# RWKV-7 half: per-head centred values, known right-hand-side terms issued a chunk early, and shared PSUM for the state and output products

A Trainium2 kernel in Tile, reviewed for correctness before it was run.

## The reference

~~~python
import jax, jax.numpy as jnp
from jax import lax
import numpy as np
D_MODEL = 2048
BATCH = 1
SEQ = 256
DEPTH = 1
CHUNK = 64
Q_BLOCK = 128
SB_HEAD_DIM = 128
SB_WIDTH = D_MODEL // 4
SB_HEADS = SB_WIDTH // SB_HEAD_DIM
FOX_HEAD_DIM = 128
FOX_WIDTH = D_MODEL // 4
FOX_HEADS = FOX_WIDTH // FOX_HEAD_DIM
RWKV_HEAD_DIM = 64
RWKV_WIDTH = D_MODEL // 2
RWKV_HEADS = RWKV_WIDTH // RWKV_HEAD_DIM
DECAY_LORA = 64
AAA_LORA = 64
GATE_LORA = 160
RWKV_IN = 3 * RWKV_WIDTH + DECAY_LORA + AAA_LORA + GATE_LORA
N_BRANCHES = 3
N_IN = 3 * SB_WIDTH + 3 * FOX_WIDTH + FOX_HEADS + RWKV_IN + N_BRANCHES * D_MODEL
D_FF = 4 * D_MODEL
RMS_EPS = 1e-6
RWKV_GN_EPS = 64e-5
kernel_name = 'hybrid_sb_fox_rwkv7_block'
def _split(x, sizes):
    points = np.cumsum(sizes)[:-1].tolist()
    return jnp.split(x, points, axis=-1)
def _rms_norm(x, gain):
    xf = x.astype(jnp.float32)
    y = xf * lax.rsqrt(jnp.mean(xf * xf, axis=-1, keepdims=True) + RMS_EPS)
    return (y * gain.astype(jnp.float32)).astype(x.dtype)
def _heads(x, n_heads):
    b, s, _ = x.shape
    return x.reshape(b, s, n_heads, -1).transpose(0, 2, 1, 3)
def _merge_heads(x):
    b, h, s, d = x.shape
    return x.transpose(0, 2, 1, 3).reshape(b, s, h * d)
def _query_blocks(x):
    b, h, s = x.shape[:3]
    x = x.reshape((b, h, s // Q_BLOCK, Q_BLOCK) + x.shape[3:])
    return jnp.moveaxis(x, 2, 0)
def _unblock(o):
    nb, b, h, qb, d = o.shape
    return o.transpose(1, 2, 0, 3, 4).reshape(b, h, nb * qb, d)
def stick_breaking_attention(q, k, v):
    s, d = q.shape[2], q.shape[3]
    scale = d ** -0.5
    kpos = jnp.arange(s)
    def block(args):
        qb, start = args
        z = jnp.einsum('bhqd,bhkd->bhqk', qb, k).astype(jnp.float32) * scale
        qpos = start + jnp.arange(Q_BLOCK)
        strict = kpos[None, :] < qpos[:, None]
        log_beta = jax.nn.log_sigmoid(z)
        log_rest = jnp.where(strict, jax.nn.log_sigmoid(-z), 0.0)
        between = lax.cumsum(log_rest, axis=3, reverse=True) - log_rest
        a = jnp.where(strict, jnp.exp(log_beta + between), 0.0)
        return jnp.einsum('bhqk,bhkd->bhqd', a.astype(v.dtype), v)
    starts = jnp.arange(s // Q_BLOCK, dtype=jnp.int32) * Q_BLOCK
    return _unblock(lax.map(block, (_query_blocks(q), starts)))
def forgetting_attention(q, k, v, log_f):
    s, d = q.shape[2], q.shape[3]
    scale = d ** -0.5
    kpos = jnp.arange(s)
    c = lax.cumsum(log_f.astype(jnp.float32), axis=2)
    def block(args):
        qb, cb, start = args
        z = jnp.einsum('bhqd,bhkd->bhqk', qb, k).astype(jnp.float32) * scale
        z = z + (cb[..., :, None] - c[..., None, :])
        qpos = start + jnp.arange(Q_BLOCK)
        causal = kpos[None, :] <= qpos[:, None]
        p = jax.nn.softmax(jnp.where(causal, z, -jnp.inf), axis=-1)
        return jnp.einsum('bhqk,bhkd->bhqd', p.astype(v.dtype), v)
    starts = jnp.arange(s // Q_BLOCK, dtype=jnp.int32) * Q_BLOCK
    return _unblock(lax.map(block, (_query_blocks(q), _query_blocks(c), starts)))
def rwkv7_time_mix(z, mu, w0, w_up, a0, a_up, g_up, k_k, k_a, r_k, ln_w, ln_b):
    b, s, _ = z.shape
    h, n = RWKV_HEADS, RWKV_HEAD_DIM
    z_prev = jnp.pad(z[:, :-1], ((0, 0), (1, 0), (0, 0)))
    z = z + (z_prev - z) * mu
    r, k, v, wd, ad, gd = _split(z, (RWKV_WIDTH,) * 3 + (DECAY_LORA, AAA_LORA, GATE_LORA))
    w_log = -jax.nn.softplus(-(w0 + jnp.tanh(wd) @ w_up)) - 0.5
    a = jax.nn.sigmoid(a0 + ad @ a_up)
    g = jax.nn.sigmoid(gd) @ g_up
    kk_raw = k * k_k
    k = k * (1 + (a - 1) * k_a)
    def per_head(t):
        return t.reshape(b, s, h, n).astype(jnp.float32)
    r_h, k_h, v_h, a_h, kk = map(per_head, (r, k, v, a, kk_raw))
    kk = kk / jnp.maximum(jnp.sqrt(jnp.sum(kk * kk, axis=-1, keepdims=True)), 1e-12)
    decay = jnp.exp(-jnp.exp(per_head(w_log)))
    def time_major(t):
        return t.transpose(1, 0, 2, 3).reshape(s // CHUNK, CHUNK, b, h, n)
    inputs = tuple(time_major(t) for t in (r_h, decay, k_h, v_h, kk, kk * a_h))
    def frame(state, inp):
        r_t, w_t, k_t, v_t, kk_t, kka_t = inp
        sa = jnp.einsum('bhvk,bhk->bhv', state, kk_t)
        state = (state * w_t[:, :, None, :] - sa[..., None] * kka_t[:, :, None, :]
                 + v_t[..., None] * k_t[:, :, None, :])
        return state, jnp.einsum('bhvk,bhk->bhv', state, r_t)
    def chunk(state, inp):
        return lax.scan(frame, state, inp)
    _, y = lax.scan(chunk, jnp.zeros((b, h, n, n), jnp.float32), inputs)
    y = y.reshape(s, b, h, n).transpose(1, 0, 2, 3)
    mean = jnp.mean(y, axis=-1, keepdims=True)
    var = jnp.mean(jnp.square(y - mean), axis=-1, keepdims=True)
    y = ((y - mean) * lax.rsqrt(var + RWKV_GN_EPS) * ln_w.astype(jnp.float32).reshape(h, n)
         + ln_b.astype(jnp.float32).reshape(h, n))
    y = y + jnp.sum(r_h * k_h * r_k.astype(jnp.float32), axis=-1, keepdims=True) * v_h
    return y.reshape(b, s, RWKV_WIDTH).astype(z.dtype) * g
def hybrid_mixer(u, w_in, b_forget, rwkv_mu, rwkv_w0, rwkv_w_up, rwkv_a0, rwkv_a_up, rwkv_g_up,
                 rwkv_k_k, rwkv_k_a, rwkv_r_k, rwkv_ln_w, rwkv_ln_b,
                 w_branch_a, w_branch_b, w_branch_c, w_out):
    proj = u @ w_in
    sb, fox, rw, gates = _split(proj, (3 * SB_WIDTH, 3 * FOX_WIDTH + FOX_HEADS, RWKV_IN,
                                       N_BRANCHES * D_MODEL))
    q_a, k_a, v_a = _split(sb, (SB_WIDTH,) * 3)
    y_a = _merge_heads(stick_breaking_attention(_heads(q_a, SB_HEADS), _heads(k_a, SB_HEADS),
                                                _heads(v_a, SB_HEADS)))
    q_b, k_b, v_b, f_b = _split(fox, (FOX_WIDTH,) * 3 + (FOX_HEADS,))
    log_f = jax.nn.log_sigmoid((f_b + b_forget).astype(jnp.float32)).transpose(0, 2, 1)
    y_b = _merge_heads(forgetting_attention(_heads(q_b, FOX_HEADS), _heads(k_b, FOX_HEADS),
                                            _heads(v_b, FOX_HEADS), log_f))
    y_c = rwkv7_time_mix(rw, rwkv_mu, rwkv_w0, rwkv_w_up, rwkv_a0, rwkv_a_up, rwkv_g_up,
                         rwkv_k_k, rwkv_k_a, rwkv_r_k, rwkv_ln_w, rwkv_ln_b)
    g_a, g_b, g_c = _split(jax.nn.sigmoid(gates), (D_MODEL,) * 3)
    m = g_a * (y_a @ w_branch_a) + g_b * (y_b @ w_branch_b) + g_c * (y_c @ w_branch_c)
    return m @ w_out
def setup_inputs(seed: int = 0) -> dict:
    key = jax.random.key(seed)
    ks = jax.random.split(key, 24)
    L, D = DEPTH, D_MODEL
    def nrm(k, shape, scale):
        return jax.random.normal(k, shape, jnp.float32) * scale
    return {
        'x': nrm(ks[0], (BATCH, SEQ, D), 1.0),
        'norm_mix_pre': 1.0 + nrm(ks[1], (L, D), 0.05),
        'norm_mix_post': 1.0 + nrm(ks[2], (L, D), 0.05),
        'norm_mlp_pre': 1.0 + nrm(ks[3], (L, D), 0.05),
        'norm_mlp_post': 1.0 + nrm(ks[4], (L, D), 0.05),
        'w_in': nrm(ks[5], (L, D, N_IN), D ** -0.5),
        'b_forget': 1.0 + nrm(ks[6], (L, FOX_HEADS), 0.5),
        'rwkv_mu': jax.random.uniform(ks[7], (L, RWKV_IN), jnp.float32),
        'rwkv_w0': nrm(ks[8], (L, RWKV_WIDTH), 0.5),
        'rwkv_w_up': nrm(ks[9], (L, DECAY_LORA, RWKV_WIDTH), 0.5 * DECAY_LORA ** -0.5),
        'rwkv_a0': nrm(ks[10], (L, RWKV_WIDTH), 0.1),
        'rwkv_a_up': nrm(ks[11], (L, AAA_LORA, RWKV_WIDTH), 0.5 * AAA_LORA ** -0.5),
        'rwkv_g_up': nrm(ks[12], (L, GATE_LORA, RWKV_WIDTH), GATE_LORA ** -0.5),
        'rwkv_k_k': 0.85 + nrm(ks[13], (L, RWKV_WIDTH), 0.05),
        'rwkv_k_a': 1.0 + nrm(ks[14], (L, RWKV_WIDTH), 0.05),
        'rwkv_r_k': nrm(ks[15], (L, RWKV_HEADS, RWKV_HEAD_DIM), 0.1),
        'rwkv_ln_w': 1.0 + nrm(ks[16], (L, RWKV_WIDTH), 0.05),
        'rwkv_ln_b': nrm(ks[17], (L, RWKV_WIDTH), 0.01),
        'w_branch_a': nrm(ks[18], (L, SB_WIDTH, D), SB_WIDTH ** -0.5),
        'w_branch_b': nrm(ks[19], (L, FOX_WIDTH, D), FOX_WIDTH ** -0.5),
        'w_branch_c': nrm(ks[20], (L, RWKV_WIDTH, D), RWKV_WIDTH ** -0.5),
        'w_out': nrm(ks[21], (L, D, D), D ** -0.5),
        'w_mlp_up': nrm(ks[22], (L, D, D_FF), D ** -0.5),
        'w_mlp_down': nrm(ks[23], (L, D_FF, D), D_FF ** -0.5),
    }
def reference(x, norm_mix_pre, norm_mix_post, norm_mlp_pre, norm_mlp_post, w_in, b_forget,
              rwkv_mu, rwkv_w0, rwkv_w_up, rwkv_a0, rwkv_a_up, rwkv_g_up, rwkv_k_k, rwkv_k_a,
              rwkv_r_k, rwkv_ln_w, rwkv_ln_b, w_branch_a, w_branch_b, w_branch_c, w_out,
              w_mlp_up, w_mlp_down):
    for l in range(DEPTH):
        u = _rms_norm(x, norm_mix_pre[l])
        mix = hybrid_mixer(u, w_in[l], b_forget[l], rwkv_mu[l], rwkv_w0[l], rwkv_w_up[l],
                           rwkv_a0[l], rwkv_a_up[l], rwkv_g_up[l], rwkv_k_k[l], rwkv_k_a[l],
                           rwkv_r_k[l], rwkv_ln_w[l], rwkv_ln_b[l], w_branch_a[l], w_branch_b[l],
                           w_branch_c[l], w_out[l])
        x = x + _rms_norm(mix, norm_mix_post[l])
        hdn = jnp.square(jax.nn.relu(_rms_norm(x, norm_mlp_pre[l]) @ w_mlp_up[l]))
        x = x + _rms_norm(hdn @ w_mlp_down[l], norm_mlp_post[l])
    return x
_drawn_inputs = setup_inputs
def setup_inputs(seed=0):
    import zlib
    import numpy as np
    out = dict(_drawn_inputs(seed))
    spreads = {}
    factors = {'rwkv_k_k': 52.361, 'rwkv_ln_w': 2.799, 'rwkv_ln_b': 25.048}
    for name, (base, spread) in spreads.items():
        noise = np.random.default_rng([zlib.crc32(name.encode()), seed]).standard_normal(out[name].shape)
        drawn = base * np.exp(spread * noise) if base else spread * noise
        out[name] = __import__('jax').numpy.asarray(drawn.astype(out[name].dtype))
    for name, factor in factors.items():
        out[name] = (out[name] * factor).astype(out[name].dtype)
    return out
~~~

## The kernel before

This version passed the check below.

Parts that the change does not touch are left out, as marked.

~~~python
import math
from contextlib import ExitStack
import numpy as np
import concourse.bass as bass
import concourse.tile as tile
from concourse import mybir
from concourse._compat import with_exitstack
F32 = mybir.dt.float32
F32R = mybir.dt.float32r
AF = mybir.ActivationFunctionType
ALU = mybir.AluOpType
AX = mybir.AxisListType
PSUM = bass.MemoryType.PSUM
T = 256
D = 2048
KT = 16
AHEAD = 1
SETTLE = 2.6
US = 0.227
HALF = 1024
EPS = 1e-6
CE = -0.5 * math.exp(-0.5)
GN_EPS = 64e-5
ATT_SCALE = 128.0 ** -0.5
PC = {}
# ... lines 26 to 30 left out
NPAR = _c
MU_R, MU_K, MU_V, MU_X, MU_Y, MU_Z = 0, 8, 16, 24, 25, 26
CC = {}
# ... lines 34 to 38 left out
NCON = _c
@with_exitstack
def hybrid_block(ctx, tc, xt, x, gains, params, consts, lora, gup, wst, out):
    nc = tc.nc
    V, A, G, PE = nc.vector, nc.scalar, nc.gpsimd, nc.tensor
    cpool = ctx.enter_context(tc.tile_pool(name="cpool", bufs=1))
    wpool = ctx.enter_context(tc.tile_pool(name="wpool", bufs=1))
    pkpool = ctx.enter_context(tc.tile_pool(name="pkpool", bufs=1))
    tpool = ctx.enter_context(tc.tile_pool(name="tpool", bufs=1))
    pg = ctx.enter_context(tc.tile_pool(name="pg", bufs=1, space=PSUM))
    pm = ctx.enter_context(tc.tile_pool(name="pm", bufs=1, space=PSUM))
    dp = ctx.enter_context(tc.tile_pool(name="dp", bufs=1, space=bass.MemoryType.DRAM))
# ... lines 51 to 54 left out
    def gps():
        return pg.tile([128, 512], F32, tag="gps", name=nm("gps"), bufs=4)
    def mps():
        return pm.tile([128, 512], F32, tag="mps", name=nm("mps"), bufs=4)
    def pk():
        return pkpool.tile([128, 512], F32R, tag="pk", name=nm("pk"), bufs=24)
    def tmp(n=T):
        return tpool.tile([128, T], F32, tag="tmp", name=nm("tmp"), bufs=3)
    ident = cpool.tile([128, 128], F32, name="ident")
    par = cpool.tile([128, NPAR], F32, name="par")
# ... lines 65 to 99 left out
    def finish(key=None):
        while threads if key is None else key not in done:
            clock[0] += US
            tick(0.0)
# ... lines 104 to 107 left out
    def wraw(n=None):
        raw = wpool.tile([128, HALF], F32, tag="raw", name=nm("raw"), bufs=3)
# ... lines 110 to 112 left out
    def wsplit(raw):
        hi = wpool.tile([128, HALF], F32R, tag="whi", name=nm("whi"), bufs=3)
        lo = wpool.tile([128, HALF], F32R, tag="wlo", name=nm("wlo"), bufs=3)
# ... lines 116 to 118 left out
    def wnext():
        while len(wq) < 1 + AHEAD and (order or wpos[0] < wst.shape[0]):
            wsplit(wraw(order.pop(0) if order else None))
            if side:
                side.pop(0)()
        return wq.pop(0)
    def gemm(ps, hi, lo, pks, first, last, tick=lambda us: None):
        n = len(pks)
        for i in range(n - 1 if last else n):
            PE.matmul(ps, hi[:, i * 128:i * 128 + 128], pks[i], start=first and i == 0, stop=False)
            if i % 2:
                tick(2 * US)
        for i in range(n):
            PE.matmul(ps[:, 0:T], lo[:, i * 128:i * 128 + 128], pks[i][:, 0:T], start=False, stop=False)
            if i % 4 == 3:
                tick(2 * US)
        if last:
            PE.matmul(ps, hi[:, (n - 1) * 128:n * 128], pks[n - 1], start=False, stop=True)
    def unit(pks):
        ps = gps()
# ... lines 139 to 142 left out
    def tok(pks, lag=1):
# ... lines 144 to 146 left out
        def prod(hl, k0, tt):
            for w, parts in ((hl[0], (0, T)), (hl[1], (0,))):
                for k in (k0, k0 + 1):
                    for part in parts:
                        c = part + tt * 128
                        PE.matmul(ps[tt], pks[k][:, c:c + 128], w[:, (k - k0) * 512:(k - k0) * 512 + 512],
                                  start=k == 0 and part == 0 and w is hl[0], stop=w is hl[1] and k == n - 1)
                    if k == k0 + 1 or w is hl[0]:
                        tick(2 * US)
        for k0 in range(0, n, 2):
# ... lines 157 to 161 left out
            for w, parts in ((hl[0], (0, T)), (hl[1], (0,))):
                for k in (k0, k0 + 1):
                    for tt in range(2):
                        for part in parts:
                            c = part + tt * 128
                            PE.matmul(ps[tt], pks[k][:, c:c + 128], w[:, (k - k0) * 512:(k - k0) * 512 + 512],
                                      start=k == 0 and part == 0 and w is hl[0], stop=False)
                        tick(len(parts) * US)
        yield ps[0]
# ... lines 171 to 194 left out
    rp = p1.enter_context(tc.tile_pool(name="rp", bufs=1))
    con = rp.tile([128, NCON - 128], F32, name="con")
    def g1(w=T):
        return rp.tile([128, T], F32, tag="g1", name=nm("g1"), bufs=20)
    dum = cpool.tile([128, 1], F32, name="dum")
    G.memset(dum, 0.0)
    A.activation(dum, dum, AF.Tanh)
    X0 = rp.tile([128, KT, T], F32, tag="SC", name="x0", bufs=1)
    A6 = rp.tile([128, 6, T], F32, tag="b6", name="a6", bufs=1)
# ... lines 204 to 210 left out
    cst = cpool.tile([128, 4], F32, name="cst")
    for i, v in enumerate((CE, GN_EPS, -0.5)):
        G.memset(cst[:, i:i + 1], v)
    omu = cpool.tile([128, 27], F32, name="omu")
    wah = cpool.tile([128, 24], F32, name="wah")
    oka = cpool.tile([128, 8], F32, name="oka")
# ... lines 217 to 220 left out
    def xsplit(k):
        if k < 8:
            u = rp.tile([128, 512], F32R, tag="BK", name=nm("xpk"), bufs=8)
        elif k < 12:
            if k % 2 == 0:
                xt2.append(rp.tile([128, 2, 512], F32R, tag="XT", name=nm("xpk"), bufs=2))
            u = xt2[-1][:, k % 2, :]
        elif k == 12:
            u = rp.tile([128, 512], F32R, tag="At", name=nm("xpk"), bufs=2)
# ... lines 230 to 232 left out
        xpk.append(u)
    def first(n):
        wsplit(raws.pop(n) if n in raws else wraw(n))
        return wq.pop()
    qb = [gps() for _ in range(3)]
    for h in range(2):
        w = {}
        for k in range(8 * h, 8 * h + 8):
            xsplit(k)
            i = k - 8 * h
            if i in (0, 3, 5):
                j = len(w)
                w[j] = first(2 * j + h)
                for i2 in range(i):
                    PE.matmul(qb[j], w[j][0][:, i2 * 128:i2 * 128 + 128], xpk[8 * h + i2], start=h == i2 == 0, stop=False)
            for j in w:
                PE.matmul(qb[j], w[j][0][:, i * 128:i * 128 + 128], xpk[k], start=h == i == 0, stop=False)
        for j in w:
            for i in range(8):
                PE.matmul(qb[j][:, 0:T], w[j][1][:, i * 128:i * 128 + 128], xpk[8 * h + i][:, 0:T], start=False,
                          stop=h == 1 and i == 7)
    wpos[0] = 6
    rstd = rp.tile([128, T], F32, tag="kkr", name="rstd1", bufs=1)
    def norm():
        for i in range(8):
# ... lines 258 to 260 left out
            else:
                b = 2 + 2 * (i % 2)
                A.activation(A6[:, b:b + 2, :], xf, AF.Square)
                V.tensor_tensor(A6[:, 0:2, :], A6[:, 0:2, :], A6[:, b:b + 2, :], ALU.add)
        ps = mps()
        for i in range(2):
            PE.matmul(ps[:, 0:T], C("ones"), A6[:, i, :], start=i == 0, stop=i == 1)
# ... lines 268 to 287 left out
    side.extend(lambda k=k: normed(k) for k in range(10, KT))
    done["sbq"], done["sbk"] = qk[:4], qk[4:]
    def sb_mix():
        yield "sb"
        q, k, v = done["sbq"], done["sbk"], done["sbv"]
        W = rp.tile([128, 16 * 256], F32, tag="SC", name="sbt", bufs=1)
        z, t = (W[:, 1536 * i:1536 * i + 1536].rearrange("p (a b) -> p a b", a=4) for i in range(2))
        m0 = rp.tile([128, 4, 384], F32, tag="b6", name="sbm", bufs=1)
        zh, zl = [], []
        for h in range(4):
            ps = mps()
            PE.matmul(ps[:, 0:256], k[h][:, 0:128], q[h], start=True, stop=True)
            PE.matmul(ps[:, 256:384], k[h][:, 128:256], q[h][:, 128:256], start=True, stop=True)
# ... lines 301 to 309 left out
        tri = rp.tile([128, 2, 128], F32R, tag="At", name="tri", bufs=2)
# ... lines 311 to 320 left out
        zh = rp.tile([128, 4, 384], F32R, tag="b6", name="sbh", bufs=1)
        zl = [rp.tile([128, 2, 384], F32R, tag="XT", name="sbl", bufs=2) for _ in range(2)]
# ... lines 323 to 327 left out
        for hp in range(2):
            ps = mps()
            hs = slice(2 * hp, 2 * hp + 2)
            for i in range(2):
                for n, zp in enumerate((zh[:, hs], zl[hp])):
                    PE.matmul(ps[:, i * 256:i * 256 + 256], tri[:, 0], zp[:, i, 0:256], start=i == n == 0, stop=False)
            for n, zp in enumerate((zh[:, hs], zl[hp])):
                PE.matmul(ps.rearrange("p (a b) -> p a b", a=2)[:, :, 128:256], tri[:, 1], zp[:, :, 256:384],
                          start=False, stop=n == 1)
            V.tensor_tensor(t[:, hs, 0:256], ps.rearrange("p (a b) -> p a b", a=2),
                            t[:, 2 * hp:2 * hp + 2, 0:256], ALU.add)
            if hp == 0:
                yield 4.0
        ps = mps()
        PE.matmul(ps.rearrange("p (a b) -> p a b", a=4), tri[:, 0], zh[:, :, 256:384], start=True, stop=False)
        for hp in range(2):
            PE.matmul(ps[:, 256 * hp:256 * hp + 256].rearrange("p (a b) -> p a b", a=2), tri[:, 0],
                      zl[hp][:, :, 256:384], start=False, stop=hp == 1)
        V.tensor_tensor(t[:, :, 256:384], ps.rearrange("p (a b) -> p a b", a=4), t[:, :, 256:384], ALU.add)
        yield 3.0
# ... lines 348 to 355 left out
        for h in range(4):
            ps = mps()
            PE.matmul(ps[:, 0:256], v[0][:, h * 128:h * 128 + 128], t[:, h, 0:256], start=True, stop=False)
            PE.matmul(ps[:, 128:256], v[1][:, h * 128:h * 128 + 128], t[:, h, 256:384], start=False, stop=True)
            y = pk()
            split(ps[:, 0:256], y)
            out.append(y)
            if h % 2:
                yield 2.5
        done["ya"] = out
    def fox_mix():
        yield "fox"
        q, k, v, f = done["foxq"], done["foxk"], done["foxv"], done["zz"]
        R = slice(32, 36)
        W = rp.tile([128, 16 * 256], F32, tag="SC", name="foxt", bufs=1)
        F6 = rp.tile([128, 6, T], F32, tag="b6", name="foxf", bufs=1)
# ... lines 372 to 383 left out
        lh, ll, pick = (rp.tile([128, T], F32R, tag=tag, name=nm("lf"), bufs=1)[R] for tag in ("lw", "tha", "kkr"))
# ... lines 385 to 387 left out
        yield 9.0
        ps = mps()
        for tt in range(2):
            PE.matmul(ps[:, tt * 4:tt * 4 + 4], lf[:, tt * 128:tt * 128 + 128], C("ident", R, 32, 36),
                      start=True, stop=True)
        sm = cpool.tile([128, 40], F32, name="foxsm")
        ct, mx, nm_, su, ri = (sm[:, 8 * i:8 * i + 8] for i in range(5))
        V.tensor_copy(ct, ps[:, 0:8])
        for hp in range(2):
            ps = mps()
            for i in range(2):
                for part in (lh, ll):
# ... lines 400 to 404 left out
        for h in range(4):
            ps = mps()
            PE.matmul(ps[:, 0:128], q[h][:, 0:128], k[h][:, 0:128], start=True, stop=True)
            PE.matmul(ps[:, 128:384], q[h][:, 128:256], k[h], start=True, stop=True)
# ... lines 409 to 431 left out
        for h in range(4):
            ps = mps()
            for i in range(3):
                PE.transpose(ps[:, i * 128:i * 128 + 128], w[:, h, i * 128:i * 128 + 128], C("ident"))
# ... lines 436 to 438 left out
        for h in range(4):
            ps = mps()
            PE.matmul(ps[:, 0:256], v[0][:, h * 128:h * 128 + 128], pT[:, h, 0:256], start=True, stop=False)
            PE.matmul(ps[:, 128:256], v[1][:, h * 128:h * 128 + 128], pT[:, h, 256:384], start=False, stop=True)
            y = pk()
            split(ps[:, 0:256], y)
            out.append(y)
            if h % 2:
                yield 2.5
        done["yb"] = out
    def shift(ps, i, dst, n=128):
        b, t = tmp(), tmp()
        zp = rp.tile([128, T + 1], F32, tag="zp", name=nm("zp"), bufs=2)
# ... lines 452 to 457 left out
    bones = rp.tile([128, 128], F32R, name="bones")
    syh, syl, z3 = (rp.tile([128, T], F32R, name=n) for n in ("syh", "syl", "z3"))
    def rwkv_lora():
        yield "lora"
        xl, sy, zz = done["zx"], done["zy"], done["zz"]
        lows = rp.tile([128, 4, T], F32R, tag="m", name="lows", bufs=4)
        A.activation(xl[0:64], xl[0:64], AF.Tanh)
# ... lines 465 to 471 left out
        xal = rp.tile([128, T], F32R, tag="zy", name="xal", bufs=1)
# ... lines 473 to 481 left out
        zl = tpool.tile([128, T], F32R, tag="tmp", name=nm("tmp"), bufs=3)
# ... lines 483 to 486 left out
        A.activation(z3[64:96], zl[0:32].bitcast(F32), AF.Copy)
        done["low"] = ((lows[:, 0], lows[:, 2]), (lows[:, 1], xal), lows[:, 3].rearrange("p (a b) -> p a b", a=2))
        yield 2.0
    def rwkv_half(hf):
        PR = range(4 * hf, 4 * hf + 4)
        xw, xa, wl = done["low"]
        kn, kx = {}, {}
        B6 = rp.tile([128, 6, T], F32, tag="b6", name=nm("b6"), bufs=1)
        rin = [B6[:, i, :] for i in range(4)]
        lor = {}
        def lora_load(p):
            if p in PR:
                lor[p] = rp.tile([128, 2, 128], F32, tag="lor", name=nm("lor"), bufs=1)
                for r in (0, 64):
                    nc.scalar.dma_start(out=lor[p][r:r + 64], in_=lora.rearrange("(s r) c -> r s c", s=2)
                                        [:, :, p * 128:p * 128 + 128])
        def lora_split(p):
            if p in PR:
                raw = lor[p]
                A.activation(wl, raw, AF.Copy)
                for i, r in enumerate((slice(64, 128), slice(0, 64))):
                    V.tensor_tensor(wl[r, i], raw[r, i], wl[r, i].bitcast(F32), ALU.subtract)
        lora_load(PR[0])
        for i, p in enumerate(PR):
            yield f"k{p}"
            kx[p] = done[f"k{p}"]
            A.activation(rin[i], kx[p], AF.Square, scale=P("kk", p))
        sq, sqh = [], []
        for i2 in range(2):
            s = B6[:, 2 * i2:2 * i2 + 2, :]
            hl = [rp.tile([128, 2, T], F32R, tag="BK", name=nm("sqh"), bufs=8) for _ in range(2)]
            A.activation(hl[0], s, AF.Copy)
            V.tensor_tensor(hl[1], s, hl[0].bitcast(F32), ALU.subtract)
            sqh.append(hl)
        yield 3.8
        for i2 in range(2):
            ri = B6[:, 2 * i2:2 * i2 + 2, :]
            ps = mps()
            for n, part in enumerate(sqh[i2]):
                PE.matmul(ps.rearrange("p (a b) -> p a b", a=2), bones, part, start=n == 0, stop=n == 1)
            sq.append(rp.tile([128, 2, T], F32, tag="At", name=nm("sq"), bufs=2))
            V.tensor_scalar(sq[i2], ps.rearrange("p (a b) -> p a b", a=2), 1e-24, None, ALU.max)
        for i2 in range(2):
            A.activation(B6[:, 2 * i2:2 * i2 + 2, :], sq[i2], AF.Ln, scale=float(2.0 ** 20))
        for i2 in range(2):
            ri = B6[:, 2 * i2:2 * i2 + 2, :]
            A.activation(ri, ri, AF.Exp, scale=-0.5)
        yield 4.5
        sc = B6[:, 4:6, :]
        for i2 in range(2):
            ri = B6[:, 2 * i2:2 * i2 + 2, :]
            V.tensor_scalar(ri, ri, 1024.0, None, ALU.mult)
            V.tensor_tensor(sc, ri, ri, ALU.mult)
            yield 2.0
            V.tensor_tensor(sc, sc, sq[i2], ALU.mult)
            V.tensor_scalar(sc, sc, -0.5, 1.5, ALU.mult, ALU.add)
            V.tensor_tensor(ri, ri, sc, ALU.mult)
            yield 3.0
        SC = rp.tile([128, 32, 128], F32, tag="SC", name=nm("SC"), bufs=1)
        At, Bt, Kt, bon = {}, {}, {}, {}
        lora_split(PR[0])
        ecol = rp.tile([128, 4, 4], F32, tag="ecol", name=nm("ecol"), bufs=2)
        for i, p in enumerate(PR):
            ps = mps()
            ps2 = mps()
            for j, (q, x2) in enumerate(((ps, xw), (ps2, xa))):
                for n in range(2):
                    PE.matmul(q[:, 0:T], wl[:, j], x2[n], start=n == 0, stop=n == 1)
            lora_load(p + 1)
            lw = rp.tile([128, T], F32, tag="lw", name=nm("lw"), bufs=1)
            c = rp.tile([128, T], F32, tag="kkr", name=nm("cs"), bufs=1)
            th = rp.tile([128, T], F32, tag="tha", name=nm("tha"), bufs=1)
            ep = rp.tile([128, 4, 65], F32, tag="ep", name=nm("ep"), bufs=1)
# ... lines 560 to 573 left out
            kn[p] = rp.tile([128, T], F32, tag="kkr", name=nm("kkr"), bufs=1)
            V.scalar_tensor_tensor(kn[p], kx[p], P("kk", p), rin[i], ALU.mult, ALU.mult)
            V.scalar_tensor_tensor(th, th, 1.0, em, ALU.add, ALU.mult)
            At[p] = rp.tile([128, 4, 128], F32, tag="At", name=nm("At"), bufs=2)
            Bt[p] = rp.tile([128, 4, 128], F32, tag="BK", name=nm("Bt"), bufs=8)
            kn4 = kn[p].rearrange("p (c t) -> p c t", c=4)
            G.tensor_tensor(Bt[p][:, :, 0:64], kn4, ep[:, :, 0:64], ALU.mult)
            V.scalar_tensor_tensor(At[p][:, :, 0:64], kn4, -0.5, th.rearrange("p (c t) -> p c t", c=4),
                                   ALU.mult, ALU.mult)
# ... lines 583 to 585 left out
            yield f"r{p}"
            r = done[f"r{p}"]
            G.tensor_tensor(Bt[p][:, :, 64:128], r.rearrange("p (c t) -> p c t", c=4), ep[:, :, 1:65], ALU.mult)
            V.scalar_tensor_tensor(kp, r, P("rk", p), kp, ALU.mult, ALU.mult)
            kph = rp.tile([128, T], F32R, tag="lw", name=nm("kph"), bufs=1)
            kpl = rp.tile([128, T], F32R, tag="tha", name=nm("kpl"), bufs=1)
# ... lines 592 to 594 left out
            yield f"v{p}"
            v = done[f"v{p}"]
            yield 4.5
            pss = [mps(), mps()]
            for cc in range(4):
                for h in range(2):
                    hr = slice(64 * h, 64 * h + 64)
                    PE.matmul(pss[h][:, cc * 128:cc * 128 + 128], At[p][hr, cc, :], Bt[p][hr, cc, :],
                              start=True, stop=True)
            psk = mps()
            for cc in range(4):
                PE.transpose(psk[:, cc * 128:cc * 128 + 128], At[p][:, cc, :], C("ident"))
            psb = mps()
            PE.matmul(psb[:, 0:T], bones, kph, start=True, stop=False)
            PE.matmul(psb[:, 0:T], bones, kpl, start=False, stop=True)
            for h in range(2):
                s0 = i * 8 + h * 4
                V.tensor_tensor(SC[:, s0:s0 + 4, :], pss[h].rearrange("p (c t) -> p c t", c=4),
                                C("scm").unsqueeze(1).to_broadcast([128, 4, 128]), ALU.mult)
            Kt[p] = rp.tile([128, 4, 128], F32, tag="BK", name=nm("Kt"), bufs=8)
            A.activation(Kt[p], psk.rearrange("p (c t) -> p c t", c=4), AF.Copy)
            bon[p] = g1()
            V.tensor_tensor(bon[p], psb[:, 0:T], v, ALU.mult)
            yield 3.0
        HC = (slice(0, 64), slice(64, 128))
        XT = []
        if hf:
            yield "gn0"
        for i2 in range(2):
            ps = mps()
            for cc in range(4):
                for i, p in enumerate(PR[2 * i2:2 * i2 + 2]):
                    PE.matmul(ps[HC[i], cc * 128:cc * 128 + 128], done[f"v{p}"][:, cc * 64:cc * 64 + 64], C("cen"),
                              start=cc == 0, stop=cc == 3)
            X = rp.tile([128, 2, 4, 128], F32, tag="XT", name=nm("XT"), bufs=2)
            for i in range(2):
                A.activation(X[64:128, i], ps[HC[i]].rearrange("p (c t) -> p c t", c=4), AF.Copy)
            XT.append(X)
        U = rp.tile([64, 32, 32], F32, tag="b6", name=nm("U"), bufs=1)
        Ti = rp.tile([64, 32, 32], F32, tag="Ti", name=nm("Ti"), bufs=1)
        tp = rp.tile([64, T], F32, tag="kkr", name=nm("tp"), bufs=1)
        Tf = Ti.rearrange("p a b -> p (a b)")
        G.memset(Tf, 0.0)
        G.memset(Tf[:, 0:1024:33], 1.0)
        for b in range(2):
            br = slice(32 * b, 32 * b + 32)
            V.transpose(out=U[br], in_=SC[br, :, 32 * b:32 * b + 32].rearrange("s l t -> s t l"))
            yield 4.0
        for s in range(31):
            n, m = 31 - s, s + 1
            t3 = tp[:, 0:n * m].rearrange("p (a b) -> p a b", a=n)
            V.tensor_tensor(t3, U[:, s + 1:32, s:s + 1].to_broadcast([64, n, m]),
                            Ti[:, s:s + 1, 0:m].to_broadcast([64, n, m]), ALU.mult)
            V.tensor_tensor(Ti[:, s + 1:32, 0:m], Ti[:, s + 1:32, 0:m], t3, ALU.add)
            yield 0.5 + n * m * 3.2e-3
        TW = rp.tile([64, 32, 32], F32, tag="b6", name=nm("TW"), bufs=1)
        V.transpose(out=TW[0:32].rearrange("t l i -> t i l"), in_=Ti[0:32].rearrange("l t i -> l i t"))
        yield 3.0
        for b in range(2):
            br = slice(32 * b, 32 * b + 32)
            V.transpose(out=SC[br, :, 32 * b:32 * b + 32].rearrange("i l t -> i t l"), in_=Ti[br])
            yield 3.0 if b == 0 else 4.5
        ps = mps()
        for j in range(32):
            PE.matmul(ps[32 * (j % 4):32 * (j % 4) + 32, j // 4 * 32:j // 4 * 32 + 32], SC[0:32, j, 32:64],
                      TW[0:32, j, :], start=True, stop=True)
        for g in range(4):
            A.activation(TW[32:64, g:32:4, :], ps[32 * g:32 * g + 32, 0:256].rearrange("p (a b) -> p a b", a=8), AF.Copy)
        yield 3.2
        ps = mps()
        for j in range(32):
            PE.matmul(ps[32 * (j % 4):32 * (j % 4) + 32, j // 4 * 32:j // 4 * 32 + 32], TW[32:64, j, :],
                      SC[32:64, j, 32:64], start=True, stop=True)
        for g in range(4):
            A.activation(SC[0:32, g:32:4, 32:64], ps[32 * g:32 * g + 32, 0:256].rearrange("p (a b) -> p a b", a=8),
                         AF.Copy)
        yield 3.2
        PB = rp.tile([128, 4, 128], F32, tag="PB", name=nm("PB"), bufs=1)
        G.memset(PB, 0.0)
        y = {p: g1() for p in PR}
        def duo(ps, hc, d):
            return ps[hc, 128 * d:128 * d + 128].rearrange("p (a b) -> p a b", a=2)
        for c in range(4):
            ps = mps()
            if c:
                for h, hc in enumerate(HC):
                    for i, p in enumerate(PR):
                        PE.matmul(ps[hc, 64 * i:64 * i + 64], Bt[p][:, c, 0:64], PB[:, i, hc],
                                  start=i == 0, stop=False)
            for i in range(4):
                for h, hc in enumerate(HC):
                    PE.matmul(ps[hc, 64 * i:64 * i + 64], SC[64:128, i * 8 + h * 4 + c, 0:64],
                              XT[i // 2][64:128, i % 2, c, hc], start=c == 0 and i == 0, stop=i == 3)
            rhs = rp.tile([64, 4, 128], F32, tag="rh", name=nm("rh"), bufs=1)
            A.activation(rhs[:, :, HC[0]], ps[HC[0], 0:256].rearrange("p (a b) -> p a b", a=4), AF.Copy)
            V.tensor_copy(rhs[:, :, HC[1]], ps[HC[1], 0:256].rearrange("p (a b) -> p a b", a=4))
            yield 2.0
            ps = mps()
            for i in range(4):
                for h, hc in enumerate(HC):
                    PE.matmul(ps[hc, 64 * i:64 * i + 64], SC[0:64, i * 8 + h * 4 + c, 0:64], rhs[:, i, hc],
                              start=i == 0, stop=i == 3)
            for d in range(2):
                A.activation(XT[d][0:64, :, c, HC[0]], duo(ps, HC[0], d), AF.Copy)
                V.tensor_copy(XT[d][0:64, :, c, HC[1]], duo(ps, HC[1], d))
            yield 2.2
            psp, psy = mps() if c < 3 else None, mps()
            if c < 3:
                for i, p in enumerate(PR):
                    for h, hc in enumerate(HC):
                        PE.matmul(psp[hc, 64 * i:64 * i + 64], Kt[p][:, c, hc], XT[i // 2][:, i % 2, c, hc],
                                  start=i == 0, stop=i == 3)
            for i, p in enumerate(PR):
                for h, hc in enumerate(HC):
                    PE.matmul(psy[hc, 64 * i:64 * i + 64], XT[i // 2][:, i % 2, c, hc], SC[:, i * 8 + h * 4 + c, 64:128],
                              start=i == 0, stop=c == 0 and i == 3)
            if c:
                for i, p in enumerate(PR):
                    PE.matmul(psy[:, 64 * i:64 * i + 64], PB[:, i, :], Bt[p][:, c, 64:128], start=False, stop=i == 3)
            if c < 3:
                for h, hc in enumerate(HC):
                    s, e = PB[hc, :, hc], ecol[hc, :, c:c + 1].to_broadcast([64, 4, 64])
                    q = psp[hc, 0:256].rearrange("p (a b) -> p a b", a=4)
                    if c:
                        V.tensor_tensor(s, q, s, ALU.add)
                        V.tensor_tensor(s, s, e, ALU.mult)
                    else:
                        V.tensor_tensor(s, q, e, ALU.mult)
            for i, p in enumerate(PR):
                A.activation(y[p][:, c * 64:c * 64 + 64], psy[:, 64 * i:64 * i + 64], AF.Copy)
            yield 2.6
        start(gate_norm(hf, y, bon))
    def gate_norm(hf, y, bon):
        PR = range(4 * hf, 4 * hf + 4)
        gqs, grs = {}, {}
        def gup_load(p):
            gqs[p] = gq = rp.tile([128, 2, 128], F32, tag="zp", name=nm("gup"), bufs=2)
            G.memset(gq[96:128, 1, :], 0.0)
# ... lines 733 to 735 left out
        def gup_split(p):
            if p in PR:
                gq = gqs[p]
                grs[p] = gr = rp.tile([128, 3, 128], F32R, tag=("PB", "rh")[p % 2], name=nm("gup"), bufs=1)
# ... lines 740 to 742 left out
        hi = rp.tile([128, 4, T], F32R, tag="XT", name=nm("gn"), bufs=2)
        lo = rp.tile([128, 4, T], F32R, tag="XT", name=nm("gn"), bufs=2)
        sc = rp.tile([128, 4, T], F32, tag="Ti", name=nm("gn"), bufs=1)
        for i, p in enumerate(PR):
            A.activation(sc[:, i, :], y[p], AF.Square)
            if i % 2:
                pr = slice(i - 1, i + 1)
                A.activation(hi[:, pr], sc[:, pr], AF.Copy)
                V.tensor_tensor(lo[:, pr], sc[:, pr], hi[:, pr].bitcast(F32), ALU.subtract)
                gup_load(PR[i // 2])
                yield 2.0
        pss = [mps(), mps()]
        for i2, ps in enumerate(pss):
            for n, part in enumerate((hi, lo)):
                PE.matmul(ps.rearrange("p (a b) -> p a b", a=2), bones, part[:, 2 * i2:2 * i2 + 2], start=n == 0,
                          stop=n == 1)
        var = rp.tile([128, 4, T], F32, tag="XT", name=nm("gn"), bufs=2)
        ri = rp.tile([128, 4, T], F32, tag="XT", name=nm("gn"), bufs=2)
        for i2, ps in enumerate(pss):
            A.activation(var[:, 2 * i2:2 * i2 + 2], ps.rearrange("p (a b) -> p a b", a=2), AF.Identity, scale=1.0 / 64,
                         bias=cst[:, 1:2])
        yield 2.0
        rsqrt(ri, var, sc)
        gup_split(PR[0])
        gup_split(PR[1])
        yield 5.0 if hf else 7.0
        gup_load(PR[2])
        gup_load(PR[3])
        yield 2.5 if hf else 4.5
        for i, p in enumerate(PR):
            V.tensor_tensor(y[p], y[p], ri[:, i, :], ALU.mult)
            A.activation(y[p], y[p], AF.Identity, scale=P("lnw", p), bias=P("lnb", p))
            V.tensor_tensor(y[p], y[p], bon[p], ALU.add)
            gr = grs[p]
            ps = mps()
            for n, (j, x2) in enumerate(((0, syh), (0, syl), (2, syh), (1, z3))):
                PE.matmul(ps[:, 0:T], gr[:, j], x2, start=n == 0, stop=n == 3)
            gup_split(p + 2)
            V.tensor_tensor(y[p], ps[:, 0:T], y[p], ALU.mult)
            yc[p] = y[p]
            yield 2.0 if hf else 2.8
        mark(f"gn{hf}")
    def mixers():
        yield from sb_mix()
        yield from fox_mix()
        yield from rwkv_lora()
        for hf in range(2):
            yield from rwkv_half(hf)
    start(mixers())
    def vtok():
        vs = []
        for ps in tok(upk):
            v = rp.tile([128, 512], F32, tag="BK", name=nm("vtok"), bufs=8)
# ... lines 796 to 809 left out
    def low_rank(i):
        nme, n = (("zx", 128), ("zy", 128), ("zz", 36))[i]
        ps = unit(upk)
        z = rp.tile([128, T], F32, tag=nme, name=nme, bufs=1)
        if n < 128:
            G.memset(z, 0.0)
        shift(ps, MU_X + i, z[0:n], n)
        done[nme] = z
    done["sbv"] = vtok()
    mark("sb")
    low_rank(2)
    for s in ("q", "k"):
        lst = []
        for h in range(4):
# ... lines 824 to 826 left out
            lst.append(t)
        done["fox" + s] = lst
    done["foxv"] = vtok()
    mark("fox")
    low_rank(0)
    low_rank(1)
    mark("lora")
    for hf in range(2):
        for s, mo in (("k", MU_K), ("r", MU_R), ("v", MU_V)):
            for p in range(4 * hf, 4 * hf + 4):
                ps = unit(upk)
                d = g1()
                shift(ps, mo + p, d)
                mark(f"{s}{p}", d)
    finish("yb")
    ya, yb = done["ya"], done["yb"]
    def gate(where="th"):
        ths = []
        for ps in tok(upk):
            if where == "g1":
                th = [g1(), g1()]
            else:
                th = [rp.tile([128, 512], F32, tag=where, name=nm("th"), bufs=3 if where == "th" else 8)]
# ... lines 850 to 853 left out
        return ths
    def branch(ys, ths, m, first, out=None):
        for tt, ps in enumerate(tok(ys)):
            n = 512 // len(ths[tt])
            for i, th in enumerate(ths[tt]):
                cs = slice(i * n, i * n + n)
                if first:
                    V.scalar_tensor_tensor(m[tt][:, cs], th, 1.0, ps[:, cs], ALU.add, ALU.mult)
                else:
# ... lines 863 to 865 left out
    for g in range(4):
        m = rp.tile([128, 2, 512], F32, tag="m", name=nm("m"), bufs=4)
        m = [m[:, 0], m[:, 1]]
        branch(ya, gate(), m, True)
        branch(yb, gate(), m, False)
        ms.append(m)
    thc = [gate(), gate("g1"), gate("BK"), gate("BK")]
# ... lines 873 to 879 left out
    def turns():
        for g in range(4):
            yield f"m{g}"
            for j in range(4):
                ps = mps()
                for tt in range(2):
                    PE.transpose(ps[:, tt * 128:tt * 128 + 128], ms[g][tt][:, j * 128:j * 128 + 128], C("ident"))
# ... lines 887 to 890 left out
    for g in range(4):
        if g < 3:
            branch(ycp, thc[g], ms[g], False)
        else:
            m = [pk().bitcast(F32) for _ in range(2)]
            branch(ycp, thc[g], ms[g], False, m)
            ms[g] = m
        mark(f"m{g}")
    p1.close()
    p2 = ctx.enter_context(tc.tile_pool(name="p2", bufs=1))
    def fm():
        return p2.tile([128, 7, 128], F32R, tag="fm", name=nm("fm"), bufs=16)
# ... lines 903 to 906 left out
    def rstd_of(ss, eps, sums):
        if sums is None:
            sums = cpool.tile([128, 1], F32, name=nm("ssum"))
# ... lines 910 to 912 left out
        r = cpool.tile([128, 1], F32, name=nm("rs"))
# ... lines 914 to 917 left out
    x1 = [p2.tile([128, D], F32, tag="x1", name=nm("x1"), bufs=2) for _ in range(2)]
# ... lines 919 to 923 left out
    mg = [p2.tile([128, D], F32, tag="y", name=nm("mg"), bufs=2) for _ in range(2)]
    def junk():
        return p2.tile([128, 512], F32, tag="junk", name=nm("junk"), bufs=2)
# ... lines 927 to 929 left out
    ss2 = cpool.tile([128, 2, 4], F32, name="ss2")
# ... lines 931 to 952 left out
    ss3 = cpool.tile([128, 2, 4], F32, name="ss3")
# ... lines 954 to 958 left out
    for k2 in range(0, KT, 2):
        while len(trs) < min(k2 // 2 + 4, 8):
            trs.append(mps())
            turned(2 * len(trs) - 2, 0)
        if k2 == 8:
# ... lines 964 to 973 left out
    xs = [dp.tile([128, D], F32, name=nm("xs")) for _ in range(2)]
    AF_ = {1: 0, 2: 1, 4: 2, 7: 3, 5: 4, 6: 5, 3: 6}
    SIZES = (12, 16, 16, 12, 8)
    FIRST = [sum(SIZES[:b]) for b in range(5)]
    work, urgent, tasks, hl = [], [], [], {}
    ahead, spare, made, kinds, units = [AHEAD], [], [0], [0], [0]
    def emit(n):
        while n and tasks:
            tasks.pop(0)[1]()
            n -= 1
# ... lines 984 to 1004 left out
    def braw(h0, c0, n):
# ... lines 1006 to 1010 left out
        else:
            raw = p2.tile([128, HALF], F32, tag="raw2", name=nm("raw"), bufs=6)
# ... lines 1013 to 1026 left out
    ss4 = cpool.tile([128, 2, 4], F32, name="ss4")
    ys = []
    hid, fmh, fml, hp = {}, {}, {}, {}
    def up(j):
# ... lines 1031 to 1037 left out
        def post():
# ... lines 1039 to 1056 left out
            if j in (8, 9):
                e = cpool.tile([128, 2], F32, name=nm("eps4"))
# ... lines 1059 to 1065 left out
    def forms(m):
        def sums():
            h = hid[m]
            s = hid[m, 1] = p2.tile([128, 4, 128], F32, tag="sfm", name=nm("sfm"), bufs=1)
# ... lines 1070 to 1091 left out
    def down(b, sb):
# ... lines 1093 to 1125 left out
        def run(f, d, hl):
            m0 = FIRST[b] // 2 + 2 * d
            if d == 0:
                flush(("Q", f))
                Q[f] = gps() if f in (3, 7, 1) else mps()
            for m in (m0, m0 + 1):
                flush(("fm", m))
# ... lines 1133 to 1140 left out
        def acc(y, p, op=ALU.add):
            V.tensor_tensor(y, y, p, op)
        def first(y, p, op=ALU.add):
            if b == 0:
                A.activation(y, p, AF.Copy, scale=1.0 if op == ALU.add else -1.0)
# ... lines 1146 to 1179 left out
    ys.extend(p2.tile([128, D], F32, tag="y", name=nm("y"), bufs=2) for _ in range(2))
    spare.append(p2.tile([128, 2, HALF], F32R, tag="x1", name=nm("sp"), bufs=2))
    spare.append(p2.tile([128, 2, HALF], F32, tag="x1", name=nm("sp"), bufs=2))
    ahead[0] = 2
    LAST = FIRST[4] // 2
# ... lines 1185 to 1236 left out
    for g in range(4):
        gs = slice(512 * g, 512 * g + 512)
        if g == 2:
            assert not threads
            spare.clear()
            x1 = [p2.tile([128, D], F32, tag="x1", name=nm("x1"), bufs=2) for _ in range(2)]
# ... lines 1243 to 1352 left out
def kernel(**inputs):
# ... lines 1354 to 1357 left out
    for name, a in _arrays(inputs).items():
        a = np.ascontiguousarray(a)
        arrays[f"in_{name}_dram"] = a
        args.append(nc.dram_tensor(f"in_{name}_dram", a.shape, mybir.dt.from_np(a.dtype),
                                   kind="ExternalInput").ap())
    args.append(nc.dram_tensor("out_0_dram", (T, D), F32, kind="ExternalOutput").ap())
# ... lines 1364 to 1369 left out
~~~

## The change

The change shortens the serial chunk recurrence of the RWKV branch. Products that do not need the running state are issued ahead by a generator, `known(c)`, and interleaved with the triangular solve of the preceding chunk, so that matmuls on the two row halves of the PE array can overlap. The centred-value product and the state product are cut to K=64 per head, with one PSUM bank per head so that the different row halves of each of these products never share a bank. The state-update and output products move into the two halves of one bank, and the second half's front is delayed so the first half's group norm can run first.

~~~diff
--- before.py
+++ after.py
@@ -506,8 +506,10 @@
                 A.activation(wl, raw, AF.Copy)
                 for i, r in enumerate((slice(64, 128), slice(0, 64))):
                     V.tensor_tensor(wl[r, i], raw[r, i], wl[r, i].bitcast(F32), ALU.subtract)
         lora_load(PR[0])
+        if hf:
+            yield 8.0
         for i, p in enumerate(PR):
             yield f"k{p}"
             kx[p] = done[f"k{p}"]
             A.activation(rin[i], kx[p], AF.Square, scale=P("kk", p))
@@ -619,18 +621,23 @@
         HC = (slice(0, 64), slice(64, 128))
         XT = []
         if hf:
             yield "gn0"
+        pss = [mps(), mps()]
         for i2 in range(2):
-            ps = mps()
             for cc in range(4):
-                for i, p in enumerate(PR[2 * i2:2 * i2 + 2]):
-                    PE.matmul(ps[HC[i], cc * 128:cc * 128 + 128], done[f"v{p}"][:, cc * 64:cc * 64 + 64], C("cen"),
-                              start=cc == 0, stop=cc == 3)
-            X = rp.tile([128, 2, 4, 128], F32, tag="XT", name=nm("XT"), bufs=2)
-            for i in range(2):
-                A.activation(X[64:128, i], ps[HC[i]].rearrange("p (c t) -> p c t", c=4), AF.Copy)
-            XT.append(X)
+                for h, hc in enumerate(HC):
+                    for i, p in enumerate(PR[2 * i2:2 * i2 + 2]):
+                        PE.matmul(pss[h][HC[i], i2 * 256 + cc * 64:i2 * 256 + cc * 64 + 64],
+                                  done[f"v{p}"][hc, cc * 64:cc * 64 + 64], C("cen", hc, 64 * h, 64 * h + 64),
+                                  start=i2 == cc == 0, stop=i2 == 1 and cc == 3)
+        for i2 in range(2):
+            XT.append(rp.tile([128, 2, 4, 128], F32, tag="XT", name=nm("XT"), bufs=2))
+        for h, hc in enumerate(HC):
+            for i2 in range(2):
+                for i in range(2):
+                    A.activation(XT[i2][64:128, i, :, hc], pss[h][HC[i], 256 * i2:256 * i2 + 256]
+                                 .rearrange("p (c t) -> p c t", c=4), AF.Copy)
         U = rp.tile([64, 32, 32], F32, tag="b6", name=nm("U"), bufs=1)
         Ti = rp.tile([64, 32, 32], F32, tag="Ti", name=nm("Ti"), bufs=1)
         tp = rp.tile([64, T], F32, tag="kkr", name=nm("tp"), bufs=1)
         Tf = Ti.rearrange("p a b -> p (a b)")
@@ -659,8 +666,17 @@
             PE.matmul(ps[32 * (j % 4):32 * (j % 4) + 32, j // 4 * 32:j // 4 * 32 + 32], SC[0:32, j, 32:64],
                       TW[0:32, j, :], start=True, stop=True)
         for g in range(4):
             A.activation(TW[32:64, g:32:4, :], ps[32 * g:32 * g + 32, 0:256].rearrange("p (a b) -> p a b", a=8), AF.Copy)
+        def known(c):
+            xy = mps(), mps()
+            for i in range(4):
+                for h, hc in enumerate(HC):
+                    yield PE.matmul(xy[h][HC[i % 2 ^ h], 64 * (i // 2):64 * (i // 2) + 64],
+                                    SC[64:128, i * 8 + h * 4 + c, 0:64], XT[i // 2][64:128, i % 2, c, hc],
+                                    start=i < 2, stop=c == 0 and i >= 2)
+            yield xy
+        *_, xy = known(0)
         yield 3.2
         ps = mps()
         for j in range(32):
             PE.matmul(ps[32 * (j % 4):32 * (j % 4) + 32, j // 4 * 32:j // 4 * 32 + 32], TW[32:64, j, :],
@@ -674,32 +690,33 @@
         y = {p: g1() for p in PR}
         def duo(ps, hc, d):
             return ps[hc, 128 * d:128 * d + 128].rearrange("p (a b) -> p a b", a=2)
         for c in range(4):
-            ps = mps()
             if c:
-                for h, hc in enumerate(HC):
-                    for i, p in enumerate(PR):
-                        PE.matmul(ps[hc, 64 * i:64 * i + 64], Bt[p][:, c, 0:64], PB[:, i, hc],
-                                  start=i == 0, stop=False)
-            for i in range(4):
-                for h, hc in enumerate(HC):
-                    PE.matmul(ps[hc, 64 * i:64 * i + 64], SC[64:128, i * 8 + h * 4 + c, 0:64],
-                              XT[i // 2][64:128, i % 2, c, hc], start=c == 0 and i == 0, stop=i == 3)
-            rhs = rp.tile([64, 4, 128], F32, tag="rh", name=nm("rh"), bufs=1)
-            A.activation(rhs[:, :, HC[0]], ps[HC[0], 0:256].rearrange("p (a b) -> p a b", a=4), AF.Copy)
-            V.tensor_copy(rhs[:, :, HC[1]], ps[HC[1], 0:256].rearrange("p (a b) -> p a b", a=4))
+                for i, p in enumerate(PR):
+                    for h, hc in enumerate(HC):
+                        PE.matmul(xy[h][HC[i % 2 ^ h], 64 * (i // 2):64 * (i // 2) + 64], Bt[p][hc, c, 0:64],
+                                  PB[hc, i, hc], start=False, stop=i >= 2)
+            rhs = rp.tile([64, 2, 2, 2, 64], F32, tag="rh", name=nm("rh"), bufs=1)
+            for g, hg in enumerate(HC):
+                A.activation(rhs[:, 0, g], xy[0][hg, 0:128].rearrange("p (a b) -> p a b", a=2), AF.Copy)
+                V.tensor_copy(rhs[:, 1, g], xy[1][hg, 0:128].rearrange("p (a b) -> p a b", a=2))
             yield 2.0
+            more = known(c + 1) if c < 3 else iter([None] * 9)
+            if c < 3:
+                first = next(more)
             ps = mps()
             for i in range(4):
                 for h, hc in enumerate(HC):
-                    PE.matmul(ps[hc, 64 * i:64 * i + 64], SC[0:64, i * 8 + h * 4 + c, 0:64], rhs[:, i, hc],
-                              start=i == 0, stop=i == 3)
+                    PE.matmul(ps[hc, 64 * i:64 * i + 64], SC[0:64, i * 8 + h * 4 + c, 0:64],
+                              rhs[:, h, i % 2 ^ h, i // 2], start=i == 0, stop=i == 3)
+                    xy = next(more)
             for d in range(2):
                 A.activation(XT[d][0:64, :, c, HC[0]], duo(ps, HC[0], d), AF.Copy)
                 V.tensor_copy(XT[d][0:64, :, c, HC[1]], duo(ps, HC[1], d))
             yield 2.2
-            psp, psy = mps() if c < 3 else None, mps()
+            ps = mps()
+            psp, psy = ps[:, 0:256], ps[:, 256:512]
             if c < 3:
                 for i, p in enumerate(PR):
                     for h, hc in enumerate(HC):
                         PE.matmul(psp[hc, 64 * i:64 * i + 64], Kt[p][:, c, hc], XT[i // 2][:, i % 2, c, hc],
@@ -709,13 +726,15 @@
                     PE.matmul(psy[hc, 64 * i:64 * i + 64], XT[i // 2][:, i % 2, c, hc], SC[:, i * 8 + h * 4 + c, 64:128],
                               start=i == 0, stop=c == 0 and i == 3)
             if c:
                 for i, p in enumerate(PR):
-                    PE.matmul(psy[:, 64 * i:64 * i + 64], PB[:, i, :], Bt[p][:, c, 64:128], start=False, stop=i == 3)
+                    for h, hc in enumerate(HC):
+                        PE.matmul(psy[hc, 64 * i:64 * i + 64], PB[:, i, hc], Bt[p][:, c, 64:128], start=False,
+                                  stop=i == 3)
             if c < 3:
                 for h, hc in enumerate(HC):
                     s, e = PB[hc, :, hc], ecol[hc, :, c:c + 1].to_broadcast([64, 4, 64])
-                    q = psp[hc, 0:256].rearrange("p (a b) -> p a b", a=4)
+                    q = psp[hc].rearrange("p (a b) -> p a b", a=4)
                     if c:
                         V.tensor_tensor(s, q, s, ALU.add)
                         V.tensor_tensor(s, s, e, ALU.mult)
                     else:
~~~

## The check

The check is the build for the chip, then a run in the instruction-level simulator with its race detector on. The run must end, and the outputs must be finite and agree with the reference within bounds. The ways it can end:

A. it passes
B. a data race: two accesses to the same memory (SBUF, PSUM or DRAM) that nothing orders, a PSUM bank conflict among them
C. a semaphore race: a wait that different increments can meet, or an increment or clear that is not ordered with a wait and can change what the wait sees
D. deadlock or hang: instructions wait on each other for ever, whether the build finds the cycle, the simulator stops, or the run times out
E. NaN or inf turns up in an output or on the way
F. wrong values: finite, but they differ from the reference by more than the check allows
G. a read of memory that was never written or still holds another tile's data, or an access out of bounds
H. the build refuses the kernel: no space, an operand or instruction that the hardware rules do not allow, or a check of the builder such as low-precision accumulation
I. the chip stops the program with an error

## The review, before the run

**Most doubtful: `psp` and `psy` in one bank.**
- They are now `ps[:, 0:256], ps[:, 256:512]`. The `psy` matmul with `start=i == 0` clears the written-bits of the whole bank in its quadrants, `psp`'s columns included.
- By then every `psp` block has been written once and its group stopped at `i == 3`. Only bits are cleared, not data, so the later read is sound. `sb_mix` already does this with `ps[:, 0:256]` and `ps[:, 256:384]`, both `start=True`.
- No `psp` start follows a `psy` start, so the `PB` products still accumulate.
- VectorE reads `psp` and ScalarE reads `psy` in the same bank and quadrants. The Trainium skill's PSUM page says such overlapping reads collide. Tile serialises same-bank accesses of two engines within one tensor, and both views belong to one tile. This costs time, not correctness.

**Generator count.** `known` yields eight matmuls and then `xy`, nine values.
- `*_, xy = known(0)` takes the last.
- In the loop, `first = next(more)` plus eight `xy = next(more)` makes nine, so the final one returns the tuple.
- For c=3, `iter([None] * 9)` covers eight calls. Overwriting `xy` is harmless because `rhs` was copied first.
- `first` shadows an outer function that `rwkv_half` does not use.

**Layout of `xy`.** Head h, pair i sits in `HC[i % 2 ^ h]`, columns `64 * (i // 2)`.
- `rhs[:, h, g, block]` is filled from `xy[h][hg, 0:128]` and read as `rhs[:, h, i % 2 ^ h, i // 2]`, the same map.
- `start=i < 2` hits each half of each bank once. Pairs 2 and 3 find clear bits and overwrite.
- The `Bt`/`PB` products use `start=False` onto set bits and so add. `stop=i >= 2` closes both halves.

**K=64 instead of 128.** `PB` is zeroed and only `PB[hc, :, hc]` is written, so the dropped rows multiplied zeros. `C("cen", hc, 64 * h, 64 * h + 64)` is the diagonal block, which is enough if `cen` is block diagonal. The per-head group norm requires that. Operand partitions agree: `v[hc]` with `cen[hc]`, and `Bt[p][hc]` with `PB[hc]`.

**Centred values.** `pss[h][HC[i], i2*256 + cc*64]` goes to `XT[i2][64:128, i, :, hc]`, shape [64, 4, 64] on both sides. The start occurs once per bank and half, at `i2 == cc == 0`.

**Row tiles in one bank.**
- `pss[h]` sees only row half h.
- The solve uses rows 0-63 into `ps`, and the interleaved `known` uses rows 64-127 into `xy`, so the banks differ.
- `xy[0]` gets rows 64-127 from `known` and later rows 0-63 from `Bt`. Between them lie the solve, the XT copies, `psp` and the `PB` update, which the later product depends on.

**PSUM slots (`mps`, four).**
- The first-write order is xy'[0], ps, xy'[1]. The old pair with xy'[0] and `ps` makes four.
- xy'[1] needs an old `xy` slot, freed by the `rhs` copies, which wait on nothing later.
- At `psp`/`psy` the count is two `xy'`, the solve bank and the new bank, again four at most.
- `xy` is now held across yields. `gate_norm(0)` also uses `mps`, but half 1 waits on `"gn0"` first, and the main GEMMs use `gps`.

**SBUF tags and the 8 µs delay.**
- `rh` is still 512 floats per partition, and the XT order is unchanged.
- The `BK` gates must be written after half 1's eight Bt/Kt tiles. Eight gates of about 22 µs come first, plus the branches and two more gates, so 8 µs should not invert that order.
- `g1` peaks at 20 of 20 around the y tiles, as before.

**Initialisation.** `known` reads `SC[64:128, :, 0:64]` and `XT[64:128]`, both complete; the inversion touches rows 0-63 only. At c=3 the unwritten `psp` half is not read.

**Numerics.** Only the order of summation changes.

The place that deserves the least trust is the shared `psp`/`psy` bank.

A 85, B 4, C 1, D 4, E 1, F 2, G 1, H 2, I 0

Forecast: A

## The result

The version passed the check. It also gave the right result on a Trainium2 chip.

## Which parts matter

Each of these was run through the same check:

- the change without its part at lines 623 to 632 (from `for i2 in range(2):`) of the kernel before: passed the check
- the change without its part at lines 695 to 696 (from `PE.matmul(ps[hc, 64 * i:64 * i + 64], SC[0:64, i * 8 + h * 4 + c, 0:64`) of the kernel before: was refused by the build ("IndexError: slice (Some(0), Some(64), None) for dimension 2 is out of range [0, 2] for [64, 2, 2, 2, 64] /   line 98, in tick: while any([step(th) for th in list(threads)]): /   line 87, in step: r = next(th["gen"])")

## Why

**The change holds because every shared PSUM bank is cleared at the right moment, every reader uses the writer's index map, and the four-slot pool never needs a slot that waits on itself.**

**One bank for state and output.** The views are `psp, psy = ps[:, 0:256], ps[:, 256:512]`.
- In code order, all eight `psp` matmuls come first, then the `psy` matmuls with `start=i == 0`, then the `PB` products with `start=False`.
- The `psy` start clears the written-bits of `psp`'s columns as well. Nothing adds into `psp` afterwards and its data stays, so VectorE reads the right sums.
- No `psp` start follows a `psy` start, so the `PB` products find set bits and add.
- Issuing the `psp` block between the `XT` products and the `PB` products would clear `psy`'s bits. On a chip the `PB` term would then overwrite the intra-chunk term and give finite wrong values (not run).
- Both views belong to one tile, so the framework orders the VectorE read of `psp`, the ScalarE read of `psy` and the PE writes.

**Starts in `xy`.** Pair i of head h goes to `xy[h][HC[i % 2 ^ h], 64 * (i // 2):...]`.
- Pairs 0 and 1 land in different partition halves of bank h, so `start=i < 2` clears each half once. Pairs 2 and 3 overwrite on clear bits.
- On a chip, with `start=i == 0`, half of each bank would keep the bits left by the slot's previous user, and the products there would add to stale sums wherever those bits are set (not run).

**The map into `rhs`.** `rhs[:, 0, g]` and `rhs[:, 1, g]` take partition half g of banks 0 and 1. The solve reads `rhs[:, h, i % 2 ^ h, i // 2]`, which is the same map.
- The run with the old solve operand was refused, because `rhs[:, i, hc]` puts a 64-wide slice on a dimension of size 2. The two edits must therefore travel together.
- That run does not test the map itself. A `^ h` missing from the solve's read alone keeps every shape legal and would swap the pairs of head 1 (not run).

**Generator count.** `known` yields eight matmuls and then `xy`. One `first = next(more)` and eight `xy = next(more)` make nine, so the last call returns the tuple. For c = 3 the list of nine `None` covers eight calls, and `xy` has already been copied to `rhs`.

**Two row halves into one bank.** `xy[0]` receives `SC[64:128, ...]` products and later `Bt[p][hc, ...]` products on rows 0 to 63. In code order every `known(c + 1)` matmul precedes the last solve matmul of chunk c. The `XT` copies, `psp` and the `PB` update follow the solve, and the `Bt` product reads that `PB`. In that order the two do not overlap.

**Slots.** In a middle trip the first writes run `xy'[0]`, `ps`, `xy'[1]`. Two old `xy` banks and the first two of these fill four slots. `xy'[1]` takes a slot freed by the `rhs` copies, which come earlier and wait on none of the new tiles. `yield "gn0"` keeps the first group norm out of this stretch.

**K = 64.** `PB` is zeroed and written only at `PB[hc, :, hc]`, so the rows dropped from the `Bt` product multiplied zeros. For `cen`, the run with the old centred-value block, which uses all of `C("cen")`, also passed. Whole matrix and diagonal block agree within the check.

**Not settled.** No run isolates the shared bank, the early issue or `yield 8.0`. Whether the change saves time is not shown.

## On a chip

The version also gave the right result on a Trainium2 chip, so the bank sharing is not left to the simulator alone. The Trainium skill's page "PSUM — Partial Sum Buffer" says that overlapping accesses by two engines, or by matmuls from different row tiles, to one bank and quadrant raise an error or corrupt data. One good chip run agrees with the ordering argued from the code but does not prove it for every timing.

## The review in hindsight

The forecast was right. The deciding step was the bit accounting for `psp`/`psy`: "By then every `psp` block has been written once and its group stopped at `i == 3`", together with "No `psp` start follows a `psy` start". The nine-value count and the matching `xy`/`rhs` map closed two other openings for a fault.

The `cen` step was left conditional ("which is enough if `cen` is block diagonal"), supported by the per-head group norm; the run with the old centred-value block later bore it out. Two supports were thinner. "`g1` peaks at 20 of 20 around the y tiles, as before" gives a count without working it out. The `BK` order behind the 8 µs delay rests on a time estimate rather than on a dependency.

## What to carry to other kernels

When two accumulation groups are moved into one PSUM bank, list every `start=True` in issue order: a later start in the same quadrants leaves the data of a completed group in other columns alone, but it is destructive to a group that still has to add. Check separately that every engine's reads of the bank are ordered against the matmuls that write it. When a layout is permuted between a PSUM tile and its SBUF copy, write the index map once for the writer and once for the reader; an index out of range stopped the build in one run here, but a legal wrong index does not. When matmuls are issued early through a generator, count its yields against the calls to `next`, and recount the pool's slots with the tiles that now stay alive longer.
